# A change to a kernel

A Trainium2 kernel in Tile for eight cores. Each change is traced through the code before it is run; then its result is given, and at the end why.

## The inputs

From the reference program:

~~~python
D_MODEL = 1024
BATCH = 1
SEQ = 256
DEPTH = 1
DEC_BATCH = 1
DEC_SEQ = 512
PAST_LEN = 128
GRID_W = 64
D_MIX = D_MODEL
D_ATTN = D_MIX // 2
D_CONV = D_MIX - D_ATTN
HEAD_DIM = 64
N_HEADS = D_ATTN // HEAD_DIM
NA_ROWS_MAX = 8
NA_COLS = 16
CONV_WIDTH = 31
N_GROUPS = 4
EXPERTS_PER_GROUP = 8
N_EXPERTS = N_GROUPS * EXPERTS_PER_GROUP
TOP_K = 2
D_EXPERT = D_MODEL // 2
MOE_BLOCK = 128
EPS = 1e-6
D_IN = 3 * D_ATTN + 2 * D_CONV
kernel_name = 'hymba_natten_conformer_hmoe_encoder'
_drawn_inputs = setup_float32
def setup_float32(seed: int = 0) -> dict:
    key = jax.random.key(0)
    ks = jax.random.split(key, 24)
    f32 = jnp.float32
    nrm = lambda k, s, sc: jax.random.normal(k, s, f32) * sc
    return {
        'x_prompt': nrm(ks[0], (BATCH, SEQ, D_MODEL), 1.0),
        'x_sample': nrm(ks[1], (DEC_BATCH, DEC_SEQ, D_MODEL), 1.0),
        'norm1_g': 1.0 + nrm(ks[2], (DEPTH, D_MODEL), 0.02),
        'w_in': nrm(ks[3], (DEPTH, D_MODEL, D_IN), D_MODEL ** -0.5),
        'rpb': nrm(ks[4], (DEPTH, N_HEADS, 2 * NA_ROWS_MAX - 1, 2 * NA_COLS - 1), 0.1),
        'attn_out_g': 1.0 + nrm(ks[5], (DEPTH, D_ATTN), 0.02),
        'conv_w': nrm(ks[6], (DEPTH, CONV_WIDTH, D_CONV), CONV_WIDTH ** -0.5),
        'conv_b': nrm(ks[7], (DEPTH, D_CONV), 0.02),
        'conv_ln_g': 1.0 + nrm(ks[8], (DEPTH, D_CONV), 0.02),
        'conv_ln_b': nrm(ks[9], (DEPTH, D_CONV), 0.02),
        'conv_out_g': 1.0 + nrm(ks[10], (DEPTH, D_CONV), 0.02),
        'w_out': nrm(ks[11], (DEPTH, D_MIX, D_MODEL), D_MIX ** -0.5),
        'norm2_g': 1.0 + nrm(ks[12], (DEPTH, D_MODEL), 0.02),
        'w_group': nrm(ks[13], (DEPTH, D_MODEL, N_GROUPS), D_MODEL ** -0.5),
        'b_group': nrm(ks[14], (DEPTH, N_GROUPS), 0.01),
        'w_expert': nrm(ks[15], (DEPTH, N_GROUPS, D_MODEL, EXPERTS_PER_GROUP), D_MODEL ** -0.5),
        'b_expert': nrm(ks[16], (DEPTH, N_GROUPS, EXPERTS_PER_GROUP), 0.01),
        'w_e_gate': nrm(ks[17], (DEPTH, N_EXPERTS, D_MODEL, D_EXPERT), D_MODEL ** -0.5),
        'w_e_up': nrm(ks[18], (DEPTH, N_EXPERTS, D_MODEL, D_EXPERT), D_MODEL ** -0.5),
        'w_e_down': nrm(ks[19], (DEPTH, N_EXPERTS, D_EXPERT, D_MODEL), D_EXPERT ** -0.5),
        'final_g': 1.0 + nrm(ks[20], (D_MODEL,), 0.02),
    }
def setup_float32(seed=0):
    import zlib
    import numpy as np
    out = dict(_drawn_inputs(seed))
    spreads = {}
    factors = {'conv_ln_g': 2.76,
     'conv_out_g': 2.671,
     'b_group': 15.766,
     'b_expert': 15.764,
     'final_g': 8.711,
     'attn_out_g': 4.898,
     'conv_ln_b': 5.516,
     'norm2_g': 3.916}
    for name, (base, spread) in spreads.items():
        noise = np.random.default_rng([zlib.crc32(name.encode()), seed]).standard_normal(out[name].shape)
        drawn = base * np.exp(spread * noise) if base else spread * noise
        out[name] = __import__('jax').numpy.asarray(drawn.astype(out[name].dtype))
    for name, factor in factors.items():
        out[name] = (out[name] * factor).astype(out[name].dtype)
    return out
def setup_inputs():
    return {k: jnp.asarray(v).astype(jnp.bfloat16) for k, v in setup_float32(0).items()}
~~~

## The kernel

This version passes the check below.

~~~python
from contextlib import ExitStack
import numpy as np
import concourse.bass as bass
import concourse.tile as tile
from concourse import mybir
F32 = mybir.dt.float32
F16 = mybir.dt.float16
BF = mybir.dt.bfloat16
I32 = mybir.dt.int32
U32 = mybir.dt.uint32
ALU = mybir.AluOpType
AF = mybir.ActivationFunctionType
AX = mybir.AxisListType
GROUPS = [list(range(8))]
EPS = 1e-6
NEG = -60000.0
CAP = 128
BIG = 1024.0
def input_shard_spec():
    c8 = ("core_a", "core_b", "hbm")
    return {
        "rpb": (None, c8, None, None),
        "conv_w": (None, None, c8),
        "conv_b": (None, c8),
    }
def _consts():
    i = np.arange(128)
    eye = np.eye(128)
    ps = np.zeros((128, 128))
    ps[127 - ((i // 8) % 8 * 16 + i // 64 * 8 + i % 8), i] = 1.0
    pp = np.zeros((128, 128))
    pp[127 - ((i // 8) % 4 * 32 + i // 32 * 8 + i % 8), i] = 1.0
    masks = []
    for t in (0, 1, 3):
        col = 16 * t + 15 - (i % 16)
        cs = np.clip(col - 8, 0, 48)[:, None]
        key = (16 * t - 8 + np.arange(32))[None, :]
        masks.append(np.where((key >= cs) & (key < cs + 16), 0.0, NEG))
    for t in range(2):
        col = 32 * t + 31 - (i % 32)
        cs = np.clip(col - 8, 0, 48)[:, None]
        key = (32 * t - 8 + np.arange(48))[None, :]
        masks.append(np.where((key >= cs) & (key < cs + 16), 0.0, NEG))
    iota = np.broadcast_to(i[None, :], (128, 128))
    tok = ((i // 16) * 96 + i % 16)[:, None] + 16 * np.arange(6)[None, :]
    parts = [
        ("ident", eye), ("idst", np.tile(np.eye(64), (2, 1))), ("perm_s", ps), ("perm_p", pp),
        ("ms0", masks[0]), ("ms1", masks[1]), ("ms2", masks[2]), ("mp0", masks[3]), ("mp1", masks[4]),
        ("iota", iota), ("tri", (i[:, None] < i[None, :]).astype(float)), ("ones", np.ones((128, 128))),
        ("tok", tok - BIG),
    ]
    off, o = {}, 0
    for n, a in parts:
        off[n] = (o, a.shape[1])
        o += a.shape[1]
    return np.concatenate([a for _, a in parts], axis=1).astype(np.float16), off
def kernel(tc, ins, outs):
    nc = tc.nc
    V, S, T, G, Y = nc.vector, nc.scalar, nc.tensor, nc.gpsimd, nc.sync
    x_s, x_p = ins["x_sample"][0], ins["x_prompt"][0]
    out_p, out_s = outs[0][0], outs[1][0]
    cnp, coff = _consts()
    ctx = ExitStack()
    ctx.enter_context(nc.allow_non_contiguous_dma(reason="small parameter vectors"))
    kp = ctx.enter_context(tc.sbuf_pool(name="keep", bufs=1))
    wk = ctx.enter_context(tc.sbuf_pool(name="work", bufs=1))
    dp = ctx.enter_context(tc.tile_pool(name="dram", bufs=1, space=bass.MemoryType.DRAM))
    pst = ExitStack()
    p1 = pst.enter_context(tc.sbuf_pool(name="p1", bufs=1))
    pid_s = S.partition_id()
    pid_y = Y.partition_id()
    cst_d = nc.inline_tensor(cnp, name="cst16")
    cst = kp.tile([128, cnp.shape[1]], F16, name="cst")
    def C(n):
        return cst[:, coff[n][0]:coff[n][0] + coff[n][1]]
    ident, iota, ones16 = C("ident"), C("iota"), C("ones")
    xt = [p1.tile([128, 1024], BF, name=f"x{i}") for i in range(6)]
    xsv = x_s.rearrange("(r a c) f -> a r (c f)", r=8, a=8)
    xpv = x_p.rearrange("(r a c) f -> a r (c f)", r=4, a=8)
    wraw = p1.tile([128, 8, 5, 64], BF, name="wraw")
    wv = ins["w_in"][0].rearrange("(k p) (s c) -> p k s c", p=128, s=5)
    def load_x(i):
        if i < 4:
            for a in range(2):
                Y.dma_start(out=xt[i][64 * a:64 * a + 64], in_=xsv[2 * i + a].rearrange("r (c f) -> r c f", c=8))
        else:
            for a in range(4):
                Y.dma_start(out=xt[i][32 * a:32 * a + 32], in_=xpv[4 * (i - 4) + a].rearrange("r (c f) -> r c f", c=8))
    rp = p1.tile([1, 544], BF, name="rp")
    V.memset(rp[:], 0.0)
    S.dma_start(out=rp[:, 16:481], in_=ins["rpb"][0].rearrange("h a b -> h (a b)"))
    pk = p1.tile([48, 128], BF, name="pk")
    V.memset(pk[:], 0.0)
    cwv = ins["conv_w"][0]
    load_x(0)
    S.dma_start(out=cst[:], in_=cst_d[:, :])
    G.dma_start(out=pk[0:8, :], in_=ins["norm1_g"][0].rearrange("(k p) -> k p", p=128))
    load_x(1)
    S.dma_start(out=wraw[:, :, 0, :], in_=wv[:, :, 0, bass.ds(pid_s * 64, 64)])
    S.dma_start(out=wraw[:, :, 1, :], in_=wv[:, :, 1, bass.ds(pid_s * 64, 64)])
    scr = dp.tile([1, 544], BF, name="scr")
    G.dma_start(out=scr[:], in_=rp[:])
    load_x(2)
    for s in (3, 4):
        S.dma_start(out=wraw[:, :, s, :], in_=wv[:, :, s, bass.ds(pid_s * 64, 64)])
    load_x(3)
    S.dma_start(out=wraw[:, :, 2, :], in_=wv[:, :, 2, bass.ds(pid_s * 64, 64)])
    G.dma_start(out=pk[8:24, 0:64], in_=cwv[0:31:2, :])
    G.dma_start(out=pk[8:23, 64:128], in_=cwv[1:31:2, :])
    G.dma_start(out=pk[24:28, :], in_=ins["conv_out_g"][0].rearrange("(k p) -> k p", p=128))
    G.dma_start(out=pk[28:32, :], in_=ins["attn_out_g"][0].rearrange("(k p) -> k p", p=128))
    load_x(4)
    load_x(5)
    bs = p1.tile([128, 8, 32], BF, name="bs")
    bp = p1.tile([128, 4, 48], BF, name="bp")
    sa = scr[:]
    for r in range(8):
        (S if r % 2 else G).dma_start(out=bs[16 * r:16 * r + 16],
                    in_=bass.AP(sa.tensor, sa.offset + 16 - 8 + 31 * r, [[1, 16], [31, 8], [1, 32]]))
    for r in range(4):
        (S if r % 2 else G).dma_start(out=bp[32 * r:32 * r + 32],
                    in_=bass.AP(sa.tensor, sa.offset + 16 + 4 * 31 - 24 + 31 * r, [[1, 32], [31, 4], [1, 48]]))
    cb = wk.tile([128, 64], BF, name="cb")
    G.dma_start(out=cb[:], in_=ins["conv_b"][:, :].to_broadcast([128, 64]))
    g2k = wk.tile([128, 8], BF, name="g2k")
    wrb = wk.tile([128, 8, 36], BF, name="wrb")
    xo = wk.tile([96, 1024], BF, name="xo")
    lng = wk.tile([96, 512], BF, name="lng")
    lnb = wk.tile([96, 512], BF, name="lnb")
    fg = wk.tile([96, 1024], BF, name="fg")
    g2r = wk.tile([96, 1024], BF, name="g2r")
    rb = wk.tile([96, 36], BF, name="rb")
    G.dma_start(out=lng[:], in_=ins["conv_ln_g"][:, :].to_broadcast([96, 512]))
    G.dma_start(out=lnb[:], in_=ins["conv_ln_b"][:, :].to_broadcast([96, 512]))
    G.dma_start(out=g2k[:], in_=ins["norm2_g"][0].rearrange("(p k) -> p k", k=8))
    G.dma_start(out=wrb[:, :, 0:4], in_=ins["w_group"][0].rearrange("(p k) g -> p k g", k=8))
    for g in range(4):
        G.dma_start(out=wrb[:, :, 4 + 8 * g:12 + 8 * g], in_=ins["w_expert"][0][g].rearrange("(p k) e -> p k e", k=8))
    G.dma_start(out=rb[:, 0:4], in_=ins["b_group"][:, :].to_broadcast([96, 4]))
    G.dma_start(out=rb[:, 4:36], in_=ins["b_expert"][:, :, :].rearrange("l g e -> l (g e)").to_broadcast([96, 32]))
    G.dma_start(out=g2r[:], in_=ins["norm2_g"][:, :].to_broadcast([96, 1024]))
    G.dma_start(out=fg[:], in_=ins["final_g"][:].unsqueeze(0).to_broadcast([96, 1024]))
    Y.dma_start(out=xo[0:64], in_=x_s.rearrange("(t s) f -> t s f", t=4)[:, bass.ds(pid_y * 16, 16), :])
    Y.dma_start(out=xo[64:96], in_=x_p.rearrange("(t s) f -> t s f", t=2)[:, bass.ds(pid_y * 16, 16), :])
    hist = []
    def wload(out, in_):
        d = Y.dma_start(out=out, in_=in_)
        if len(hist) >= 3:
            tc.add_manual_dep(d.ins, hist[-3].ins.name,
                              mybir.DependencyInfo(mybir.DependencyClass.Sync, mybir.DependencyReason.DATA), reason="pace")
        hist.append(d)
    wo_r = wk.tile([128, 8, 1024], BF, name="wo_r")
    wov = ins["w_out"][0].rearrange("(k p) f -> p k f", p=128)
    for h in range(4):
        k0 = (4 + 2 * h) % 8
        wload(wo_r[:, k0:k0 + 2, :], wov[:, k0:k0 + 2, :])
    wg, wu, wd = [], [], []
    for g in range(4):
        e = bass.ds(pid_y + 8 * g, 1)
        for lst, key, kk in ((wg, "w_e_gate", 8), (wu, "w_e_up", 8), (wd, "w_e_down", 4)):
            a = kp.tile([128, kk, 4096 // kk], BF, name=f"{key}{g}")
            src = ins[key][0][e].rearrange("e (k p) f -> p (e k) f", p=128)
            for h in range(2):
                wload(a[:, kk // 2 * h:kk // 2 * (h + 1), :], src[:, kk // 2 * h:kk // 2 * (h + 1), :])
            lst.append(a)
    mhalf = kp.tile([128, 1], F32, name="mhalf")
    G.memset(mhalf[:], -0.5)
    onesb = kp.tile([128, 1], F16, name="onesb")
    G.memset(onesb[:], 1.0)
    zz = p1.tile([128, 832], F16, name="zz")
    G.memset(zz[:], 0.0)
    ident32 = kp.tile([128, 128], F32, name="ident32")
    identb = kp.tile([128, 128], BF, name="identb")
    zero = wk.tile([128, 1024], BF, name="zero")
    G.memset(zero[:], 0.0)
    accD = dp.tile([768, 1024], BF, name="accD")
    HD = dp.tile([768, 1024], BF, name="HD")
    junkw = kp.tile([128, 1], F32, name="junkw")
    def rpow(dst, src, mul, pool, tag, n=96):
        t = pool.tile([n, 1], F32, name=f"rp{tag}", bufs=2)
        V.tensor_scalar(t[:], src, mul, EPS, ALU.mult, ALU.add)
        G.tensor_tensor(dst, t[:], mhalf[0:n], ALU.pow)
    hT = p1.tile([128, 8, 768], F16, name="hT")
    wf = wraw[:].bitcast(F16)
    send_a = wk.tile([64, 8, 96], F16, name="send_a")
    send_c = wk.tile([128, 6, 64], F16, name="send_c")
    with tc.psum_pool(name="ps1", bufs=1) as ps:
        pkp = ps.tile([128, 48], BF, name="tp", bufs=2)
        V.tensor_copy(identb[:], ident)
        T.transpose(pkp[:], pk[:], identb[0:48, 0:48])
        pkt = kp.tile([128, 48], F32, name="pkt")
        V.tensor_copy(pkt[:], pkp[:])
        for s in (0, 1, 3, 4, 2):
            for k in range(8):
                (G if k % 2 else V).tensor_scalar(wf[:, k, s], wraw[:, k, s], pkt[:, k:k + 1], None, ALU.mult)
        for i in range(6):
            ss = p1.tile([128, 1], F32, name="ss", bufs=2)
            junk = p1.tile([128, 1024], BF, name="junk", bufs=1)
            S.activation(junk[:], xt[i][:], AF.Square, accum_out=ss[:])
            rs = p1.tile([128, 1], F32, name="rs", bufs=2)
            rpow(rs[:], ss[:], 1.0 / 1024, p1, "x", 128)
            xn = p1.tile([128, 1024], F16, name="xn", bufs=2)
            V.tensor_scalar(xn[:], xt[i][:], rs[:], None, ALU.mult)
            tp = ps.tile([128, 8, 128], F16, name="tp", bufs=2)
            for k in range(8):
                T.transpose(tp[:, k, :], xn[:, 128 * k:128 * k + 128], ident)
            V.tensor_copy(hT[:, :, 128 * i:128 * i + 128], tp[:])
        cwh = p1.tile([128, 16], F16, name="cwh")
        G.tensor_scalar(cwh[:], pkt[:, 8:24], 0.5, None, ALU.mult)
        dg = p1.tile([128, 16, 64], F16, name="dg")
        G.tensor_tensor(dg[:], C("idst").unsqueeze(1).to_broadcast([128, 16, 64]),
                        cwh[:].unsqueeze(2).to_broadcast([128, 16, 64]), ALU.mult)
        bm_s, bm_p = [], []
        for n in range(3):
            t = p1.tile([128, 8, 32], F16, name=f"bms{n}")
            G.tensor_tensor(t[:], bs[:], C(f"ms{n}").unsqueeze(1).to_broadcast([128, 8, 32]), ALU.add)
            bm_s.append(t)
        for n in range(2):
            t = p1.tile([128, 4, 48], F16, name=f"bmp{n}")
            G.tensor_tensor(t[:], bp[:], C(f"mp{n}").unsqueeze(1).to_broadcast([128, 4, 48]), ALU.add)
            bm_p.append(t)
        qT = p1.tile([64, 768], F16, name="qT")
        kT = p1.tile([64, 768], F16, name="kT")
        zzs = zz[:, 0:542]
        zzp = zz[:, 544:832]
        for j in range(3):
            o, n = 256 * j, 256
            pq = ps.tile([128, 512], F32, name="mm", bufs=4)
            for k in range(8):
                T.matmul(pq[:, 0:n], wf[:, k, 0:2, :], hT[:, k, o:o + n], start=(k == 0), stop=(k == 7))
            V.tensor_scalar(qT[:, o:o + n], pq[0:64, 0:n], 0.125, None, ALU.mult)
            S.copy(kT[:, o:o + n], pq[64:128, 0:n])
            pz = ps.tile([128, 512], F32, name="mm", bufs=4)
            na = 4 if j < 2 else 8
            nr = 8 if j < 2 else 4
            for k in range(8):
                T.matmul(pz[:, 0:n], wf[:, k, 3:5, :], hT[:, k, o:o + n].rearrange("p (a r c) -> p r a c", a=na, c=8),
                         start=(k == 0), stop=(k == 7))
            th = p1.tile([64, 256], F32, name="th", bufs=2)
            S.activation(th[:], pz[64:128, 0:n], AF.Tanh, scale=0.5)
            w = 8 * na
            for half, d in ((0, 15), (64, 14)):
                zo = d + (32 * j if j < 2 else 544)
                dst = zz[half:half + 64, zo:zo + 64 * (nr - 1) + w]
                dst = bass.AP(dst.tensor, dst.offset, [list(dst.ap[0]), [64, nr], [1, w]])
                V.scalar_tensor_tensor(dst, th[:].rearrange("p (r c) -> p r c", r=nr), 1.0,
                                       pz[0:64, 0:n].rearrange("p (r c) -> p r c", r=nr), ALU.add, ALU.mult)
        pc = ps.tile([128, 6, 64], F32, name="mm", bufs=4)
        for t in range(6):
            o = 128 * t if t < 4 else 544 + 128 * (t - 4)
            for i in range(16):
                T.matmul(pc[:, t, :], zz[:, o + 2 * i:o + 2 * i + 128], dg[:, i, :], start=(i == 0), stop=(i == 15))
        V.tensor_tensor(send_c[:], pc[:], cb[:].unsqueeze(1).to_broadcast([128, 6, 64]), ALU.add)
        pv = ps.tile([128, 8, 64], F32, name="mm", bufs=4)
        vt = p1.tile([128, 8, 64], F16, name="vt")
        blocks = {}
        spec = [("s", 8, 24), ("s", 24, 40), ("s", 40, 56), ("s", 0, 8), ("s", 56, 64), ("p", 24, 40), ("p", 0, 24), ("p", 40, 64)]
        for b, (w, c0, c1) in enumerate(spec):
            nr = 8 if w == "s" else 4
            m = nr * (c1 - c0)
            o = (0 if w == "s" else 512) + nr * c0
            blocks[(w, c0, c1)] = (b, m)
            for k in range(8):
                T.matmul(pv[0:m, b, :], hT[:, k, o:o + m], wf[:, k, 2, :], start=(k == 0), stop=(k == 7))
        S.copy(vt[:, 0:3, :], pv[:, 0:3, :])
        S.copy(vt[0:64, 3:6, :], pv[0:64, 3:6, :])
        S.copy(vt[0:96, 6:8, :], pv[0:96, 6:8, :])
        sav = send_a[:].rearrange("p (r i) (t q) -> p t r i q", r=2, t=6)
        jobs = []
        for i in range(4):
            bl = [[("s", 0, 8), ("s", 8, 24)], [("s", 8, 24), ("s", 24, 40)], [("s", 24, 40), ("s", 40, 56)], [("s", 40, 56), ("s", 56, 64)]][i]
            jobs.append(("s", i, qT[:, 128 * i:128 * i + 128], kT[:, 0:512], 8, 16 * i - 8, bm_s[(0, 1, 1, 2)[i]], bl))
        for i in range(2):
            bl = [[("p", 0, 24), ("p", 24, 40)], [("p", 24, 40), ("p", 40, 64)]][i]
            jobs.append(("p", i, qT[:, 512 + 128 * i:640 + 128 * i], kT[:, 512:768], 4, 32 * i - 8, bm_p[i], bl))
        for (w, i, q, kk, nr, base, bm, bl) in jobs:
            lo, hi = bl[0][1], bl[1][2]
            nk = hi - lo
            a0 = lo - base
            sc = ps.tile([128, nr * nk], F32, name="mm", bufs=4)
            T.matmul(sc[:], C("perm_" + w), bm[:, :, a0:a0 + nk].rearrange("p r (a c) -> p a r c", c=8), start=True, stop=False)
            T.matmul(sc[:], q, kk[:, nr * lo:nr * hi], start=False, stop=True)
            nm = p1.tile([128, 1], F32, name="nm", bufs=2)
            V.tensor_reduce(nm[:], sc[:], AX.X, ALU.max, negate=True)
            pp = p1.tile([128, nr * nk], F16, name=f"pp{w}{nk}", bufs=2)
            rsum = p1.tile([128, 1], F32, name="rsum", bufs=2)
            S.activation(pp[:], sc[:], AF.Exp, bias=nm[:], accum_out=rsum[:])
            rr = p1.tile([128, 1], F32, name="rr", bufs=2)
            V.reciprocal(rr[:], rsum[:])
            pn = p1.tile([128, nr * nk], F16, name=f"pn{w}{nk}", bufs=2)
            V.tensor_scalar(pn[:], pp[:], rr[:], None, ALU.mult)
            pt = ps.tile([128, 2, 128], F16, name="tp", bufs=2)
            ptb = p1.tile([128, 2, 128], F16, name="ptb", bufs=2)
            ot = ps.tile([64, 128], F32, name="ot", bufs=2)
            for n, key in enumerate(bl):
                b, m = blocks[key]
                T.transpose(pt[0:m, n, :], pn[:, nr * (key[1] - lo):nr * (key[2] - lo)], ident)
                (S.copy if n else V.tensor_copy)(ptb[0:m, n, :], pt[0:m, n, :])
                T.matmul(ot[:], vt[0:m, b, :], ptb[0:m, n, :].rearrange("p (a r c) -> p r a c", r=nr, c=8), start=(n == 0), stop=(n == 1))
            if w == "s":
                V.tensor_copy(sav[:, 0:4, :, i, :], ot[:].rearrange("p (t r q) -> p t r q", t=4, r=2))
            else:
                ov = ot[:].rearrange("p (t r c q) -> p t r c q", t=2, r=2, c=2)
                for r in range(2):
                    (V.tensor_copy if r else S.copy)(sav[:, 4:6, r, 2 * i:2 * i + 2, :], ov[:, :, r])
    ra8 = wk.tile([64, 8, 96], F16, name="ra8")
    ra = wk.tile([128, 4, 96], F16, name="ra")
    rc = wk.tile([96, 8, 64], F16, name="rc")
    with tc.collective(replica_groups=GROUPS, shared_outs=[rc[:]], sems=1) as cc:
        n2 = cc.remote_dma_broadcast_einops(rc[:], send_c[:], remote_sem=cc.sems[0],
                                            rearrange="R (S q) t f -> S (t q) R f", sizes={"q": 16, "t": 6})
        cc.wait_inc(cc.sems[0], n2, acquire=[rc[:]])
    with tc.collective(replica_groups=GROUPS, shared_outs=[ra8[:]], sems=1) as cc:
        n1 = cc.remote_dma_broadcast_einops(ra8[:], send_a[:], remote_sem=cc.sems[0], rearrange="R p S f -> S p R f")
        cc.wait_inc(cc.sems[0], n1, acquire=[ra8[:]])
    pst.close()
    mid = ExitStack()
    pa = mid.enter_context(tc.sbuf_pool(name="pa", bufs=1))
    p2 = pst.enter_context(tc.sbuf_pool(name="p2", bufs=1))
    V.tensor_copy(ident32[:], ident)
    wo = wo_r[:].bitcast(F16)
    for k in range(8):
        G.tensor_scalar(wo[:, k], wo_r[:, k], pkt[:, (28 + k if k < 4 else 20 + k):(29 + k if k < 4 else 21 + k)], None, ALU.mult)
    g2f = wk.tile([128, 8], F32, name="g2f")
    G.tensor_copy(g2f[:], g2k[:])
    wr = wk.tile([128, 8, 36], F32, name="wr")
    G.tensor_tensor(wr[:], wrb[:], g2f[:].unsqueeze(2).to_broadcast([128, 8, 36]), ALU.mult)
    y = pa.tile([96, 1024], F32, name="y")
    hb = pa.tile([96, 1024], BF, name="hb")
    info = wk.tile([96, 8, 4], F16, name="info")
    with tc.psum_pool(name="ps2", bufs=1) as ps:
        rcf = rc[:].rearrange("p a b -> p (a b)")
        st = p2.tile([96, 6], F32, name="st")
        V.bn_stats(st[:], rcf)
        mv = p2.tile([96, 2], F32, name="mv")
        V.bn_aggr(mv[:], st[:])
        rsd = p2.tile([96, 1], F32, name="rsd")
        rpow(rsd[:], mv[:, 1:2], 1.0, p2, "c")
        c1 = p2.tile([96, 512], F16, name="c1")
        V.tensor_scalar(c1[:], rcf, mv[:, 0:1], rsd[:], ALU.subtract, ALU.mult)
        c2 = p2.tile([96, 512], F32, name="c2")
        V.tensor_tensor(c2[:], c1[:], lng[:], ALU.mult)
        c3 = p2.tile([96, 512], F32, name="c3")
        V.tensor_tensor(c3[:], c2[:], lnb[:], ALU.add)
        c4 = p2.tile([96, 512], F32, name="c4")
        S.activation(c4[:], c3[:], AF.Tanh, scale=0.5)
        c5 = p2.tile([96, 512], F32, name="c5")
        sc4 = p2.tile([96, 1], F32, name="sc4")
        V.scalar_tensor_tensor(c5[:], c4[:], 1.0, c3[:], ALU.add, ALU.mult)
        S.activation(c4[:], c5[:], AF.Square, accum_out=sc4[:])
        s_c = p2.tile([96, 1], F32, name="s_c")
        rpow(s_c[:], sc4[:], 1.0 / 2048, p2, "c")
        c6 = p2.tile([96, 512], F16, name="c6")
        V.tensor_scalar(c6[:], c5[:], s_c[:], 0.5, ALU.mult, ALU.mult)
        ctp = ps.tile([128, 4, 96], F16, name="ctp")
        for k in range(4):
            T.transpose(ctp[:, k, :], c6[:, 128 * k:128 * k + 128], ident[0:96, 0:96])
        cT = p2.tile([128, 4, 96], F16, name="cT")
        V.tensor_copy(cT[:], ctp[:])
        for h in range(2):
            hs = slice(512 * h, 512 * h + 512)
            pm = ps.tile([96, 512], F32, name="pm", bufs=2)
            for k in range(4):
                T.matmul(pm[:], cT[:, k, :], wo[:, 4 + k, hs], start=(k == 0), stop=(k == 3))
            V.tensor_tensor(y[:, hs], pm[:], xo[:, hs], ALU.add)
        V.tensor_copy(ra[0:64], ra8[:, 0:8:2, :])
        V.tensor_copy(ra[64:128], ra8[:, 1:8:2, :])
        asq = p2.tile([128, 4, 96], F16, name="asq")
        S.activation(asq[:], ra[:], AF.Square)
        pss = ps.tile([96, 1], F32, name="pss", bufs=1)
        for r in range(4):
            T.matmul(pss[:], asq[:, r, :], onesb[:], start=(r == 0), stop=(r == 3))
        s_a = p2.tile([96, 1], F32, name="s_a")
        rpow(s_a[:], pss[:], 1.0 / 512, p2, "a")
        yss = p2.tile([96, 2], F32, name="yss")
        yT = p2.tile([128, 8, 96], F32, name="yT")
        for h in range(2):
            hs = slice(512 * h, 512 * h + 512)
            pm = ps.tile([96, 512], F32, name="pm", bufs=2)
            for r in range(4):
                T.matmul(pm[:], ra[:, r, :], wo[:, r, hs], start=(r == 0), stop=(r == 3))
            V.scalar_tensor_tensor(y[:, hs], pm[:], s_a[:], y[:, hs], ALU.mult, ALU.add)
            jy = p2.tile([96, 512], F32, name="jy", bufs=1)
            S.activation(jy[:], y[:, hs], AF.Square, accum_out=yss[:, h:h + 1])
        ysum = p2.tile([96, 1], F32, name="ysum")
        V.tensor_tensor(ysum[:], yss[:, 0:1], yss[:, 1:2], ALU.add)
        r2 = wk.tile([96, 1], F32, name="r2")
        rpow(r2[:], ysum[:], 1.0 / 1024, p2, "y")
        V.scalar_tensor_tensor(hb[:], y[:], r2[:], g2r[:], ALU.mult, ALU.mult)
        for h in range(2):
            yp = ps.tile([128, 4, 96], F32, name="yp", bufs=2)
            for k in range(4):
                T.transpose(yp[:, k, :], y[:, bass.ds(4 * h + k, 128, step=8)], ident32[0:96, 0:96])
            S.copy(yT[:, 4 * h:4 * h + 4, :], yp[:])
        pl = ps.tile([96, 36], F32, name="pl")
        for k in range(8):
            T.matmul(pl[:], yT[:, k, :], wr[:, k, :], start=(k == 0), stop=(k == 7))
        L = p2.tile([96, 36], F32, name="L")
        V.scalar_tensor_tensor(L[:], pl[:], r2[:], rb[:], ALU.mult, ALU.add)
    ngm = p2.tile([96, 1], F32, name="ngm")
    V.tensor_reduce(ngm[:], L[:, 0:4], AX.X, ALU.max, negate=True)
    ge = p2.tile([96, 4], F32, name="ge")
    gs = p2.tile([96, 1], F32, name="gs")
    S.activation(ge[:], L[:, 0:4], AF.Exp, bias=ngm[:], accum_out=gs[:])
    pen = p2.tile([96, 4], F32, name="pen")
    V.tensor_scalar(pen[:], L[:, 0:4], ngm[:], 0.0, ALU.add, ALU.is_lt)
    em = p2.tile([96, 4, 8], F32, name="em")
    V.scalar_tensor_tensor(em[:], pen[:].unsqueeze(2).to_broadcast([96, 4, 8]), -1e30,
                           L[:, 4:36].rearrange("p (g e) -> p g e", g=4), ALU.mult, ALU.add)
    emf = em[:].rearrange("p g e -> p (g e)")
    top = p2.tile([96, 8], F32, name="top")
    V.max(top[:], emf)
    nv1 = p2.tile([96, 1], F32, name="nv1")
    V.tensor_scalar(nv1[:], top[:, 0:1], -1.0, None, ALU.mult)
    ee = p2.tile([96, 32], F32, name="ee")
    S.activation(ee[:], emf, AF.Exp, bias=nv1[:])
    gsel = p2.tile([96, 32], F32, name="gsel")
    den = p2.tile([96, 1], F32, name="den")
    V.scalar_tensor_tensor(gsel[:], emf, top[:, 1:2], ee[:], ALU.is_ge, ALU.mult, accum_out=den[:])
    dd = p2.tile([96, 1], F32, name="dd")
    V.tensor_scalar(dd[:], den[:], gs[:], None, ALU.mult)
    coef = p2.tile([96, 1], F32, name="coef")
    V.reciprocal(coef[:], dd[:])
    V.tensor_scalar(info[:].rearrange("p s g -> p g s"), gsel[:].rearrange("p (g s) -> p g s", g=4),
                    coef[:], None, ALU.mult)
    rt = wk.tile([128, 6, 4], F16, name="rt")
    with tc.collective(replica_groups=GROUPS, shared_outs=[HD[:], rt[:]], sems=2) as cc:
        n1 = cc.remote_dma_broadcast_einops(HD[:], hb[:], remote_sem=cc.sems[0], repeat="R p f -> S (R p) f")
        n2 = cc.remote_dma_broadcast_einops(rt[:], info[:], remote_sem=cc.sems[1],
                                            rearrange="R (t q) S f -> S (R q) t f", sizes={"q": 16, "t": 6})
        cc.wait_inc(cc.sems[1], n2, acquire=[rt[:]])
        cc.wait_inc(cc.sems[0], n1, acquire=[HD[:]])
    pst.close()
    p3 = pst.enter_context(tc.sbuf_pool(name="p3", bufs=1))
    for t in range(6):
        (S if t % 2 else G).dma_start(out=accD[128 * t:128 * t + 128, :], in_=zero[:])
    m16 = p3.tile([128, 6, 4], F16, name="m16")
    V.tensor_scalar(m16[:], rt[:], 0.0, None, ALU.is_gt)
    posm = p3.tile([128, 6, 4], F32, name="posm")
    cnt = p3.tile([128, 4], F32, name="cnt")
    ti = p3.tile([128, 6, 4, 2], F16, name="ti")
    V.tensor_copy(ti[:, :, :, 0], C("tok").unsqueeze(2).to_broadcast([128, 6, 4]))
    V.tensor_copy(ti[:, :, :, 1], rt[:])
    def ffn(ps, g, xcol, ydst, gate, nb=2):
        pg = ps.tile([128, 4, 128], F32, name="pg", bufs=nb)
        pu = ps.tile([128, 4, 128], F32, name="pu", bufs=nb)
        for f in range(4):
            for dst, w in ((pg, wg[g]), (pu, wu[g])):
                for k in range(8):
                    T.matmul(dst[:, f, :], w[:, k, 128 * f:128 * f + 128], xcol(k), start=(k == 0), stop=(k == 7))
        sg = p3.tile([128, 4, 128], F32, name="sgl", bufs=nb)
        S.activation(sg[:], pg[:], AF.Silu)
        hid = p3.tile([128, 4, 128], BF, name="hid", bufs=nb)
        V.tensor_tensor(hid[:], sg[:], pu[:], ALU.mult)
        for h in range(2):
            py = ps.tile([128, 512], F32, name="py", bufs=2)
            for f in range(4):
                T.matmul(py[:], hid[:, f, :], wd[g][:, f, 512 * h:512 * h + 512], start=(f == 0), stop=(f == 3))
            if h:
                S.activation(ydst[:, 512 * h:512 * h + 512], py[:], AF.Copy, scale=gate)
            else:
                V.tensor_scalar(ydst[:, 512 * h:512 * h + 512], py[:], gate, None, ALU.mult)
    def tile_round(ps, g, nb=2):
        sel = p3.tile([128, 6, CAP], F16, name="sel", bufs=nb)
        for t in range(6):
            V.tensor_scalar(sel[:, t, :], iota, posm[:, t, g:g + 1], None, ALU.is_equal)
        pi = ps.tile([128, 2], F32, name="sm", bufs=1)
        for t in range(6):
            T.matmul(pi[:], sel[:, t, :], ti[:, t, g, :], start=(t == 0), stop=(t == 5))
        idx = p3.tile([128, 1], U32, name=f"idx{nb}", bufs=4)
        V.tensor_scalar(idx[:], pi[:, 0:1], BIG, None, ALU.add)
        gate = p3.tile([128, 1], F32, name=f"gate{nb}", bufs=4)
        V.tensor_copy(gate[:], pi[:, 1:2])
        xr = p3.tile([128, 1024], BF, name=f"xr{nb}", bufs=4)
        G.memset(xr[:], 0.0)
        G.indirect_dma_start(xr[:], None, HD[:], bass.IndirectOffsetOnAxis(ap=idx[:], axis=0),
                             bounds_check=767, oob_is_err=False)
        tp = ps.tile([128, 8, 128], BF, name="tp", bufs=1)
        for k in range(8):
            T.transpose(tp[:, k, :], xr[:, 128 * k:128 * k + 128], identb[:])
        xg = p3.tile([128, 8, 128], BF, name="xg", bufs=nb)
        V.tensor_copy(xg[:], tp[:])
        yb = p3.tile([128, 1024], BF, name="yb", bufs=nb)
        ffn(ps, g, lambda k: xg[:, k, :], yb, gate[:], nb)
        G.indirect_dma_start(accD[:], bass.IndirectOffsetOnAxis(ap=idx[:], axis=0), yb[:], None,
                             bounds_check=767, oob_is_err=False)
    S.activation(junkw[:], mhalf[:], AF.Silu)
    with tc.psum_pool(name="ps3", bufs=1) as ps:
        pp_ = ps.tile([128, 6, 4], F32, name="sm", bufs=1)
        T.matmul(pp_[:], C("tri"), m16[:], start=True, stop=False, skip_group_check=True)
        for t in range(5):
            T.matmul(pp_[:, t + 1:6, :], ones16, m16[:, t, :].unsqueeze(1).to_broadcast([128, 5 - t, 4]),
                     start=False, stop=(t == 4), skip_group_check=True)
        V.scalar_tensor_tensor(posm[:], pp_[:], 1.0, m16[:], ALU.add, ALU.mult)
        V.tensor_scalar(posm[:], posm[:], -1.0, None, ALU.add)
        pcn = ps.tile([128, 4], F32, name="sm", bufs=1)
        for t in range(6):
            T.matmul(pcn[:], ones16, m16[:, t, :], start=(t == 0), stop=(t == 5))
        V.tensor_copy(cnt[:], pcn[:])
        for g in range(4):
            tile_round(ps, g)
    xr = p3.tile([128, 4], F32, name="xrnd")
    V.tensor_scalar(xr[:], cnt[:], float(CAP), None, ALU.is_gt)
    for j in range(2, 6):
        V.scalar_tensor_tensor(xr[:], cnt[:], float(CAP * j), xr[:], ALU.is_gt, ALU.add)
    xi = p3.tile([1, 5], I32, name="xi")
    V.tensor_copy(xi[:, 0:4], xr[0:1, :])
    xm = p3.tile([1, 1], F32, name="xm")
    V.tensor_reduce(xm[:], xr[0:1, :], AX.X, ALU.max)
    V.tensor_copy(xi[:, 4:5], xm[:])
    over = nc.values_load(xi[0:1, 4:5], min_val=0, max_val=5)
    with tc.If(over > 0):
        for g in range(4):
            n = nc.values_load(xi[0:1, g:g + 1], min_val=0, max_val=5)
            with tc.For_i(0, n):
                V.tensor_scalar(posm[:, :, g], posm[:, :, g], -float(CAP), None, ALU.add)
                with tc.psum_pool(name=f"psx{g}", bufs=1) as ps:
                    tile_round(ps, g)
    pst.close()
    p4 = pst.enter_context(tc.sbuf_pool(name="p4", bufs=1))
    rcv = p4.tile([96, 8, 1024], BF, name="rcv")
    with tc.collective(replica_groups=GROUPS, shared_outs=[rcv[:]], sems=1) as cc:
        n1 = cc.remote_dma_broadcast_einops(rcv[:], accD[:], remote_sem=cc.sems[0],
                                            rearrange="R (S p) f -> S p R f", sizes={"S": 8})
        cc.wait_inc(cc.sems[0], n1, acquire=[rcv[:]])
    z = p4.tile([96, 1024], F32, name="z")
    zss = p4.tile([96, 2], F32, name="zss")
    with tc.psum_pool(name="ps5", bufs=1) as ps:
        for h in range(2):
            hs = slice(512 * h, 512 * h + 512)
            pz = ps.tile([96, 512], F32, name="pz", bufs=2)
            for r in range(8):
                T.matmul(pz[:], identb[0:96, 0:96], rcv[:, r, hs], start=(r == 0), stop=(r == 7))
            V.tensor_tensor(z[:, hs], pz[:], y[:, hs], ALU.add)
            jz = p4.tile([96, 512], F32, name="jz", bufs=2)
            S.activation(jz[:], z[:, hs], AF.Square, accum_out=zss[:, h:h + 1])
    zsum = p4.tile([96, 1], F32, name="zsum")
    V.tensor_tensor(zsum[:], zss[:, 0:1], zss[:, 1:2], ALU.add)
    r3 = p4.tile([96, 1], F32, name="r3")
    rpow(r3[:], zsum[:], 1.0 / 1024, p4, "z")
    o = p4.tile([96, 1024], BF, name="o")
    V.scalar_tensor_tensor(o[:], z[:], r3[:], fg[:], ALU.mult, ALU.mult)
    oall = p4.tile([96, 8, 1024], BF, name="oall")
    with tc.collective(replica_groups=GROUPS, shared_outs=[oall[:]], sems=1) as cc:
        n1 = cc.remote_dma_broadcast_einops(oall[:], o[:], remote_sem=cc.sems[0], repeat="R p f -> S p R f")
        cc.wait_inc(cc.sems[0], n1, acquire=[oall[:]])
    for t in range(6):
        dst = out_s if t < 4 else out_p
        tt = t if t < 4 else t - 4
        (Y if t % 2 else S).dma_start(
            out=dst[128 * tt:128 * tt + 128, :].rearrange("(r q) f -> q r f", r=8), in_=oall[16 * t:16 * t + 16])
    pst.close()
    mid.close()
    ctx.close()
~~~

## The check

Each version is built for the chip and then run in the instruction-level simulator with its race detector on. The run must end, and the outputs must be finite and agree with the reference within bounds. A version can fail by a data race, a semaphore race, a deadlock, NaN or inf, wrong values, a read of memory that it has not written, or a refusal by the build. The simulator fills memory that was never written with NaN and refuses most reads of bytes that still belong to an earlier tile. Tile gives a tile its slot at its first write; tiles of one tag take their slots in the order in which the code first writes them, while other ready work may be reordered; a deadlock over slots is found when the kernel is built.

## Change 1, to the kernel above

~~~diff
--- before.py
+++ after.py
@@ -75,73 +75,73 @@
         return cst[:, coff[n][0]:coff[n][0] + coff[n][1]]
     ident, iota, ones16 = C("ident"), C("iota"), C("ones")
     xt = [p1.tile([128, 1024], BF, name=f"x{i}") for i in range(6)]
-    xsv = x_s.rearrange("(r a c) f -> a r (c f)", r=8, a=8)
-    xpv = x_p.rearrange("(r a c) f -> a r (c f)", r=4, a=8)
     wraw = p1.tile([128, 8, 5, 64], BF, name="wraw")
     wv = ins["w_in"][0].rearrange("(k p) (s c) -> p k s c", p=128, s=5)
     def load_x(i):
         if i < 4:
-            for a in range(2):
-                Y.dma_start(out=xt[i][64 * a:64 * a + 64], in_=xsv[2 * i + a].rearrange("r (c f) -> r c f", c=8))
+            src = x_s.rearrange("(r i c) f -> i r c f", r=8, i=4)[i]
         else:
-            for a in range(4):
-                Y.dma_start(out=xt[i][32 * a:32 * a + 32], in_=xpv[4 * (i - 4) + a].rearrange("r (c f) -> r c f", c=8))
-    rp = p1.tile([1, 544], BF, name="rp")
+            src = x_p.rearrange("(r i c) f -> i r c f", r=4, i=2)[i - 4]
+        Y.dma_start(out=xt[i][:], in_=src)
+    def load_w(s):
+        S.dma_start(out=wraw[:, :, s, :], in_=wv[:, :, s, bass.ds(pid_s * 64, 64)])
+    rp = p1.tile([15, 80], BF, name="rp")
     V.memset(rp[:], 0.0)
-    S.dma_start(out=rp[:, 16:481], in_=ins["rpb"][0].rearrange("h a b -> h (a b)"))
     pk = p1.tile([48, 128], BF, name="pk")
     V.memset(pk[:], 0.0)
     cwv = ins["conv_w"][0]
     load_x(0)
-    S.dma_start(out=cst[:], in_=cst_d[:, :])
+    S.dma_start(out=rp[:, 24:55], in_=ins["rpb"][0][0])
     G.dma_start(out=pk[0:8, :], in_=ins["norm1_g"][0].rearrange("(k p) -> k p", p=128))
-    load_x(1)
-    S.dma_start(out=wraw[:, :, 0, :], in_=wv[:, :, 0, bass.ds(pid_s * 64, 64)])
-    S.dma_start(out=wraw[:, :, 1, :], in_=wv[:, :, 1, bass.ds(pid_s * 64, 64)])
-    scr = dp.tile([1, 544], BF, name="scr")
-    G.dma_start(out=scr[:], in_=rp[:])
-    load_x(2)
-    for s in (3, 4):
-        S.dma_start(out=wraw[:, :, s, :], in_=wv[:, :, s, bass.ds(pid_s * 64, 64)])
-    load_x(3)
-    S.dma_start(out=wraw[:, :, 2, :], in_=wv[:, :, 2, bass.ds(pid_s * 64, 64)])
     G.dma_start(out=pk[8:24, 0:64], in_=cwv[0:31:2, :])
     G.dma_start(out=pk[8:23, 64:128], in_=cwv[1:31:2, :])
     G.dma_start(out=pk[24:28, :], in_=ins["conv_out_g"][0].rearrange("(k p) -> k p", p=128))
     G.dma_start(out=pk[28:32, :], in_=ins["attn_out_g"][0].rearrange("(k p) -> k p", p=128))
+    S.dma_start(out=cst[:], in_=cst_d[:, :])
+    load_w(0)
+    load_x(1)
+    load_w(1)
+    load_x(2)
+    load_w(3)
+    load_x(3)
+    load_w(4)
+    scr_s = dp.tile([15, 16, 32], BF, name="scr_s")
+    scr_p = dp.tile([7, 32, 48], BF, name="scr_p")
+    G.dma_start(out=scr_s[:], in_=bass.AP(rp[:].tensor, rp[:].offset + 16, [list(rp[:].ap[0]), [1, 16], [1, 32]]))
+    rq = rp[4:11, :]
+    G.dma_start(out=scr_p[:], in_=bass.AP(rq.tensor, rq.offset, [list(rq.ap[0]), [1, 32], [1, 48]]))
     load_x(4)
+    load_w(2)
     load_x(5)
     bs = p1.tile([128, 8, 32], BF, name="bs")
     bp = p1.tile([128, 4, 48], BF, name="bp")
-    sa = scr[:]
-    for r in range(8):
-        (S if r % 2 else G).dma_start(out=bs[16 * r:16 * r + 16],
-                    in_=bass.AP(sa.tensor, sa.offset + 16 - 8 + 31 * r, [[1, 16], [31, 8], [1, 32]]))
-    for r in range(4):
-        (S if r % 2 else G).dma_start(out=bp[32 * r:32 * r + 32],
-                    in_=bass.AP(sa.tensor, sa.offset + 16 + 4 * 31 - 24 + 31 * r, [[1, 32], [31, 4], [1, 48]]))
+    sa = scr_s[:]
+    Y.dma_start(out=bs[:], in_=bass.AP(sa.tensor, sa.offset, [[32, 128], [512, 8], [1, 32]]))
+    sa = scr_p[:]
+    Y.dma_start(out=bp[:], in_=bass.AP(sa.tensor, sa.offset, [[48, 128], [1536, 4], [1, 48]]))
     cb = wk.tile([128, 64], BF, name="cb")
-    G.dma_start(out=cb[:], in_=ins["conv_b"][:, :].to_broadcast([128, 64]))
+    Y.dma_start(out=cb[:], in_=ins["conv_b"][:, :].to_broadcast([128, 64]))
     g2k = wk.tile([128, 8], BF, name="g2k")
-    wrb = wk.tile([128, 8, 36], BF, name="wrb")
+    wrb = wk.tile([128, 288], BF, name="wrb")
     xo = wk.tile([96, 1024], BF, name="xo")
     lng = wk.tile([96, 512], BF, name="lng")
     lnb = wk.tile([96, 512], BF, name="lnb")
     fg = wk.tile([96, 1024], BF, name="fg")
     g2r = wk.tile([96, 1024], BF, name="g2r")
     rb = wk.tile([96, 36], BF, name="rb")
-    G.dma_start(out=lng[:], in_=ins["conv_ln_g"][:, :].to_broadcast([96, 512]))
-    G.dma_start(out=lnb[:], in_=ins["conv_ln_b"][:, :].to_broadcast([96, 512]))
-    G.dma_start(out=g2k[:], in_=ins["norm2_g"][0].rearrange("(p k) -> p k", k=8))
-    G.dma_start(out=wrb[:, :, 0:4], in_=ins["w_group"][0].rearrange("(p k) g -> p k g", k=8))
-    for g in range(4):
-        G.dma_start(out=wrb[:, :, 4 + 8 * g:12 + 8 * g], in_=ins["w_expert"][0][g].rearrange("(p k) e -> p k e", k=8))
-    G.dma_start(out=rb[:, 0:4], in_=ins["b_group"][:, :].to_broadcast([96, 4]))
-    G.dma_start(out=rb[:, 4:36], in_=ins["b_expert"][:, :, :].rearrange("l g e -> l (g e)").to_broadcast([96, 32]))
-    G.dma_start(out=g2r[:], in_=ins["norm2_g"][:, :].to_broadcast([96, 1024]))
-    G.dma_start(out=fg[:], in_=ins["final_g"][:].unsqueeze(0).to_broadcast([96, 1024]))
+    Y.dma_start(out=lng[:], in_=ins["conv_ln_g"][:, :].to_broadcast([96, 512]))
+    Y.dma_start(out=lnb[:], in_=ins["conv_ln_b"][:, :].to_broadcast([96, 512]))
     Y.dma_start(out=xo[0:64], in_=x_s.rearrange("(t s) f -> t s f", t=4)[:, bass.ds(pid_y * 16, 16), :])
     Y.dma_start(out=xo[64:96], in_=x_p.rearrange("(t s) f -> t s f", t=2)[:, bass.ds(pid_y * 16, 16), :])
+    def late_params():
+        Y.dma_start(out=g2k[:], in_=ins["norm2_g"][0].rearrange("(p k) -> p k", k=8))
+        Y.dma_start(out=wrb[:, 0:32], in_=ins["w_group"][0].rearrange("(p k) g -> p (k g)", k=8))
+        Y.dma_start(out=wrb[:, 32:288].rearrange("p (g x) -> p g x", g=4),
+                    in_=ins["w_expert"][0].rearrange("g (p k) e -> p g (k e)", k=8))
+        Y.dma_start(out=rb[:, 0:4], in_=ins["b_group"][:, :].to_broadcast([96, 4]))
+        Y.dma_start(out=rb[:, 4:36], in_=ins["b_expert"][:, :, :].rearrange("l g e -> l (g e)").to_broadcast([96, 32]))
+        Y.dma_start(out=g2r[:], in_=ins["norm2_g"][:, :].to_broadcast([96, 1024]))
+        Y.dma_start(out=fg[:], in_=ins["final_g"][:].unsqueeze(0).to_broadcast([96, 1024]))
     hist = []
     def wload(out, in_):
         d = Y.dma_start(out=out, in_=in_)
@@ -154,6 +154,11 @@
     for h in range(4):
         k0 = (4 + 2 * h) % 8
         wload(wo_r[:, k0:k0 + 2, :], wov[:, k0:k0 + 2, :])
+    late_params()
+    zero = wk.tile([128, 1024], BF, name="zero")
+    V.memset(zero[:], 0.0)
+    accD = dp.tile([768, 1024], BF, name="accD")
+    HD = dp.tile([768, 1024], BF, name="HD")
     wg, wu, wd = [], [], []
     for g in range(4):
         e = bass.ds(pid_y + 8 * g, 1)
@@ -163,6 +168,10 @@
             for h in range(2):
                 wload(a[:, kk // 2 * h:kk // 2 * (h + 1), :], src[:, kk // 2 * h:kk // 2 * (h + 1), :])
             lst.append(a)
+        if g == 1:
+            for t in range(3):
+                wload(accD[256 * t:256 * t + 256, :].rearrange("(t p) f -> p t f", t=2),
+                      zero[:].unsqueeze(1).to_broadcast([128, 2, 1024]))
     mhalf = kp.tile([128, 1], F32, name="mhalf")
     G.memset(mhalf[:], -0.5)
     onesb = kp.tile([128, 1], F16, name="onesb")
@@ -171,10 +180,9 @@
     G.memset(zz[:], 0.0)
     ident32 = kp.tile([128, 128], F32, name="ident32")
     identb = kp.tile([128, 128], BF, name="identb")
-    zero = wk.tile([128, 1024], BF, name="zero")
-    G.memset(zero[:], 0.0)
-    accD = dp.tile([768, 1024], BF, name="accD")
-    HD = dp.tile([768, 1024], BF, name="HD")
+    xrow = [kp.tile([128, 1024], BF, name=f"xrow{g}") for g in range(4)]
+    for g in range(4):
+        G.memset(xrow[g][:], 0.0)
     junkw = kp.tile([128, 1], F32, name="junkw")
     def rpow(dst, src, mul, pool, tag, n=96):
         t = pool.tile([n, 1], F32, name=f"rp{tag}", bufs=2)
@@ -191,8 +199,7 @@
         pkt = kp.tile([128, 48], F32, name="pkt")
         V.tensor_copy(pkt[:], pkp[:])
         for s in (0, 1, 3, 4, 2):
-            for k in range(8):
-                (G if k % 2 else V).tensor_scalar(wf[:, k, s], wraw[:, k, s], pkt[:, k:k + 1], None, ALU.mult)
+            (G if s == 2 else V).tensor_tensor(wf[:, :, s], wraw[:, :, s], pkt[:, 0:8].unsqueeze(2).to_broadcast([128, 8, 64]), ALU.mult)
         for i in range(6):
             ss = p1.tile([128, 1], F32, name="ss", bufs=2)
             junk = p1.tile([128, 1024], BF, name="junk", bufs=1)
@@ -203,7 +210,8 @@
             V.tensor_scalar(xn[:], xt[i][:], rs[:], None, ALU.mult)
             tp = ps.tile([128, 8, 128], F16, name="tp", bufs=2)
             for k in range(8):
-                T.transpose(tp[:, k, :], xn[:, 128 * k:128 * k + 128], ident)
+                T.transpose(tp[:, k, :].rearrange("p (a r c) -> p r a c", r=8 if i < 4 else 4, c=8),
+                            xn[:, 128 * k:128 * k + 128], ident)
             V.tensor_copy(hT[:, :, 128 * i:128 * i + 128], tp[:])
         cwh = p1.tile([128, 16], F16, name="cwh")
         G.tensor_scalar(cwh[:], pkt[:, 8:24], 0.5, None, ALU.mult)
@@ -320,11 +328,15 @@
     V.tensor_copy(ident32[:], ident)
     wo = wo_r[:].bitcast(F16)
     for k in range(8):
-        G.tensor_scalar(wo[:, k], wo_r[:, k], pkt[:, (28 + k if k < 4 else 20 + k):(29 + k if k < 4 else 21 + k)], None, ALU.mult)
+        V.tensor_scalar(wo[:, k], wo_r[:, k], pkt[:, (28 + k if k < 4 else 20 + k):(29 + k if k < 4 else 21 + k)], None, ALU.mult)
     g2f = wk.tile([128, 8], F32, name="g2f")
     G.tensor_copy(g2f[:], g2k[:])
     wr = wk.tile([128, 8, 36], F32, name="wr")
-    G.tensor_tensor(wr[:], wrb[:], g2f[:].unsqueeze(2).to_broadcast([128, 8, 36]), ALU.mult)
+    G.tensor_tensor(wr[:, :, 0:4], wrb[:, 0:32].rearrange("p (k g) -> p k g", k=8),
+                    g2f[:].unsqueeze(2).to_broadcast([128, 8, 4]), ALU.mult)
+    for g in range(4):
+        G.tensor_tensor(wr[:, :, 4 + 8 * g:12 + 8 * g], wrb[:, 32 + 64 * g:96 + 64 * g].rearrange("p (k e) -> p k e", k=8),
+                        g2f[:].unsqueeze(2).to_broadcast([128, 8, 8]), ALU.mult)
     y = pa.tile([96, 1024], F32, name="y")
     hb = pa.tile([96, 1024], BF, name="hb")
     info = wk.tile([96, 8, 4], F16, name="info")
@@ -423,6 +435,7 @@
     V.reciprocal(coef[:], dd[:])
     V.tensor_scalar(info[:].rearrange("p s g -> p g s"), gsel[:].rearrange("p (g s) -> p g s", g=4),
                     coef[:], None, ALU.mult)
+    S.activation(junkw[0:96], coef[:], AF.Silu)
     rt = wk.tile([128, 6, 4], F16, name="rt")
     with tc.collective(replica_groups=GROUPS, shared_outs=[HD[:], rt[:]], sems=2) as cc:
         n1 = cc.remote_dma_broadcast_einops(HD[:], hb[:], remote_sem=cc.sems[0], repeat="R p f -> S (R p) f")
@@ -432,8 +445,6 @@
         cc.wait_inc(cc.sems[0], n1, acquire=[HD[:]])
     pst.close()
     p3 = pst.enter_context(tc.sbuf_pool(name="p3", bufs=1))
-    for t in range(6):
-        (S if t % 2 else G).dma_start(out=accD[128 * t:128 * t + 128, :], in_=zero[:])
     m16 = p3.tile([128, 6, 4], F16, name="m16")
     V.tensor_scalar(m16[:], rt[:], 0.0, None, ALU.is_gt)
     posm = p3.tile([128, 6, 4], F32, name="posm")
@@ -441,13 +452,19 @@
     ti = p3.tile([128, 6, 4, 2], F16, name="ti")
     V.tensor_copy(ti[:, :, :, 0], C("tok").unsqueeze(2).to_broadcast([128, 6, 4]))
     V.tensor_copy(ti[:, :, :, 1], rt[:])
-    def ffn(ps, g, xcol, ydst, gate, nb=2):
-        pg = ps.tile([128, 4, 128], F32, name="pg", bufs=nb)
-        pu = ps.tile([128, 4, 128], F32, name="pu", bufs=nb)
+    sr = [T.shape_register(g) for g in range(4)]
+    ci = p3.tile([1, 4], I32, name="ci")
+    def load_n(g):
+        n = nc.values_load(ci[0:1, g:g + 1], engines=[mybir.EngineType.PE], min_val=1, max_val=CAP)
+        T.move_shape([sr[g]], [[(1, n)]])
+    def ffn(ps, g, xcol, ydst, gate, acc, nb=2):
+        pg, pu = acc
+        load_n(g)
         for f in range(4):
             for dst, w in ((pg, wg[g]), (pu, wu[g])):
                 for k in range(8):
-                    T.matmul(dst[:, f, :], w[:, k, 128 * f:128 * f + 128], xcol(k), start=(k == 0), stop=(k == 7))
+                    T.matmul(dst[:, f, :].shape_from_register(sr[g]), w[:, k, 128 * f:128 * f + 128], xcol(k).shape_from_register(sr[g]),
+                             start=(k == 0), stop=(k == 7))
         sg = p3.tile([128, 4, 128], F32, name="sgl", bufs=nb)
         S.activation(sg[:], pg[:], AF.Silu)
         hid = p3.tile([128, 4, 128], BF, name="hid", bufs=nb)
@@ -460,7 +477,14 @@
                 S.activation(ydst[:, 512 * h:512 * h + 512], py[:], AF.Copy, scale=gate)
             else:
                 V.tensor_scalar(ydst[:, 512 * h:512 * h + 512], py[:], gate, None, ALU.mult)
-    def tile_round(ps, g, nb=2):
+    def hidden_banks(ps, n):
+        r = []
+        for i in range(n):
+            r.append((ps.tile([128, 4, 128], F32, name=f"pg{i}"), ps.tile([128, 4, 128], F32, name=f"pu{i}")))
+            for b in r[-1]:
+                V.memset(b[:], 0.0)
+        return r
+    def tile_round(ps, g, acc, nb=2):
         sel = p3.tile([128, 6, CAP], F16, name="sel", bufs=nb)
         for t in range(6):
             V.tensor_scalar(sel[:, t, :], iota, posm[:, t, g:g + 1], None, ALU.is_equal)
@@ -471,8 +495,7 @@
         V.tensor_scalar(idx[:], pi[:, 0:1], BIG, None, ALU.add)
         gate = p3.tile([128, 1], F32, name=f"gate{nb}", bufs=4)
         V.tensor_copy(gate[:], pi[:, 1:2])
-        xr = p3.tile([128, 1024], BF, name=f"xr{nb}", bufs=4)
-        G.memset(xr[:], 0.0)
+        xr = xrow[g]
         G.indirect_dma_start(xr[:], None, HD[:], bass.IndirectOffsetOnAxis(ap=idx[:], axis=0),
                              bounds_check=767, oob_is_err=False)
         tp = ps.tile([128, 8, 128], BF, name="tp", bufs=1)
@@ -481,11 +504,11 @@
         xg = p3.tile([128, 8, 128], BF, name="xg", bufs=nb)
         V.tensor_copy(xg[:], tp[:])
         yb = p3.tile([128, 1024], BF, name="yb", bufs=nb)
-        ffn(ps, g, lambda k: xg[:, k, :], yb, gate[:], nb)
+        ffn(ps, g, lambda k: xg[:, k, :], yb, gate[:], acc, nb)
         G.indirect_dma_start(accD[:], bass.IndirectOffsetOnAxis(ap=idx[:], axis=0), yb[:], None,
                              bounds_check=767, oob_is_err=False)
-    S.activation(junkw[:], mhalf[:], AF.Silu)
     with tc.psum_pool(name="ps3", bufs=1) as ps:
+        banks = hidden_banks(ps, 2)
         pp_ = ps.tile([128, 6, 4], F32, name="sm", bufs=1)
         T.matmul(pp_[:], C("tri"), m16[:], start=True, stop=False, skip_group_check=True)
         for t in range(5):
@@ -497,8 +520,9 @@
         for t in range(6):
             T.matmul(pcn[:], ones16, m16[:, t, :], start=(t == 0), stop=(t == 5))
         V.tensor_copy(cnt[:], pcn[:])
+        V.tensor_scalar(ci[:], cnt[0:1, :], 1.0, float(CAP), ALU.max, ALU.min)
         for g in range(4):
-            tile_round(ps, g)
+            tile_round(ps, g, banks[g % 2])
     xr = p3.tile([128, 4], F32, name="xrnd")
     V.tensor_scalar(xr[:], cnt[:], float(CAP), None, ALU.is_gt)
     for j in range(2, 6):
@@ -514,8 +538,10 @@
             n = nc.values_load(xi[0:1, g:g + 1], min_val=0, max_val=5)
             with tc.For_i(0, n):
                 V.tensor_scalar(posm[:, :, g], posm[:, :, g], -float(CAP), None, ALU.add)
+                V.tensor_scalar(cnt[0:1, g:g + 1], cnt[0:1, g:g + 1], -float(CAP), None, ALU.add)
+                V.tensor_scalar(ci[:, g:g + 1], cnt[0:1, g:g + 1], 1.0, float(CAP), ALU.max, ALU.min)
                 with tc.psum_pool(name=f"psx{g}", bufs=1) as ps:
-                    tile_round(ps, g)
+                    tile_round(ps, g, hidden_banks(ps, 1)[0])
     pst.close()
     p4 = pst.enter_context(tc.sbuf_pool(name="p4", bufs=1))
     rcv = p4.tile([96, 8, 1024], BF, name="rcv")
~~~

### Trace

**Step 1. The hunks in order.**
- `load_x`: one DMA per `xt[i]`, in a new row order.
- `rp` becomes [15, 80]. `scr` becomes `scr_s` [15,16,32] and `scr_p` [7,32,48]. `bs` and `bp` are each read by one DMA.
- Parameter loads move to queue `Y`. `wrb` becomes [128, 288], and `late_params` is new.
- `zero` and `accD` move earlier, with zeroing of `accD` inside the weight loop.
- `xrow`: four keep tiles, memset once by `G`.
- Weight scaling: one tensor_tensor per `s`.
- The `xn` transposes write through a permuted output.
- `wo` scaling goes to `V`. `wr` is built in five pieces.
- The `Silu` warm-up moves to before the collective and reads `coef`.
- `accD` zeroing in `p3` is removed. `sr` and `ci` are new, and the gate/up matmuls take a register shape.
- `hidden_banks`: `pg0`, `pu0`, `pg1`, `pu1` in PSUM, memset.
- `tile_round` takes `acc` and `xrow[g]`. The overflow loop also updates `cnt` and `ci`.

**Step 2. Does the new row order still give the old `hT`?** Before, sample tile i put token r·64+(2i+a)·8+c on partition 64a+8r+c. The new source `"(r i c) f -> i r c f"` has c' = 0..15, so partition 16r+c' with c' = 8a+c. The transpose output `"p (a r c) -> p r a c"` with r=8, c=8 has a=2. Input row 16r+8a+c therefore lands at column 64a+8r+c. For r=0, a=1, c=0, partition 16 goes to column 64; for r=7, a=1, c=7, 127 goes to 127. For the prompt, r=4, c'=32 and a=4: row 32r+8a+c goes to column 32a+8r+c, the old order. The two agree.

**Step 3. Is a permuted fp16 transpose output legal in PSUM?** The Trainium skill's PSUM page says a transpose of 2-byte elements writes pairs as 4-byte words, and misplaces elements under a stepped output or odd runs. Here the innermost run is 8 elements at unit step, starting at multiples of 8 elements, which is 16 bytes. Every pair is an aligned word, so each element lands at its own address. The pattern is a partition dim plus three free dims.

**Step 4. Is the bias the same?** Old `bs[16r+p, a, c]` read rpb row r+a, index p+c−8. New `rp[:, 24:55]` holds index 0 at column 24. `scr_s[row,p,c]` = `rp[row, 16+p+c]`, index p+c−8. The read `[[32,128],[512,8],[1,32]]` gives 32(16r+p)+512a+c, which is row r+a; its largest is 7+7=14, the last of 15.

For `bp`, the old index was p+c−24 in row 4+r+a. `rq = rp[4:11]` from column 0 gives the same index. The read `[[48,128],[1536,4],[1,48]]` gives row r+a ≤ 6 of seven. Largest columns are 16+15+31=62 and 31+47=78, both under 80. Positions outside the 31 hold memset zeros instead of a neighbouring row's values. Every such key lies outside the window, where `NEG` is added.

Repeated source elements are allowed; destinations are named once. The later dims step inside one partition's row and stay within it, so the SBUF access-pattern warning does not apply.

**Step 5. Parameters on `Y`.** `wrb[:, 0:32]` holds (k g), and `wrb[:, 32+64g:96+64g]` holds (k e). The five `wr` products read exactly those under the same splits, writing columns 0:4 and 4+8g:12+8g, up to 36. `late_params()` is called before those reads. `bs` waits for `scr_s`, which waits for `rp`, loaded on `S`; nothing on that path waits for a later `Y` transfer, so no cycle forms.

**Step 6. Weight scaling.** `wf[:, :, s]` is [128,8,64] over the same bytes as its input, both two bytes wide, and `pkt[:, 0:8]` broadcasts along 64. Element positions coincide. Both inputs start at partition 0.

**Step 7. `accD` zeroing.** Trips t=0,1,2 cover rows 0–255, 256–511 and 512–767, all 768. `V.memset(zero[:], 0.0)` stands before them. The scatters come later and name the same DRAM tile, so the tracked write-after-write orders them.

**Step 8. Space.** Keep grows 8192 bytes. Keep is about 109.6 thousand bytes, work 34.4 thousand and p1 55.6 thousand: 199,680 against about 208 KiB. p3 loses the old 8192-byte `xr` tag. PSUM in `ps3`: four hidden banks, `sm` 1, `tp` 1, `py` 2, exactly eight. `psx` takes six after `ps3` closes.

**Step 9. Can columns past n in `pg`/`pu` be unwritten?** Matmuls now write n columns, yet `S.activation(sg[:], pg[:], AF.Silu)` reads 128. For g=0 and 1, `V.memset(b[:], 0.0)` wrote them. For g=2 and 3, `banks[g % 2]` holds g=0's or 1's finite sums. `start=True` on each f clears written bits over the bank, but not data, and each group of eight k ends before the next f in that bank starts. So the bits of a finished f are not needed again. Stale columns stay finite.

**Step 10. Do stale columns reach the result?** Token column j becomes row j of `py`. Rows j ≥ cnt have no selected token, so `pi` is 0: gate 0, idx 1024, beyond `bounds_check=767`. They are multiplied by zero and not scattered.

**Step 11. Is n right?** `cnt` is the sum of `m16`, and `posm` numbers selected tokens 0..cnt−1. With cnt 48, columns 0–47 are computed; with cnt 0, n=1 and column 0 is gated off; with cnt 200, n=128. In the overflow loop `posm` and `cnt` both drop 128, giving 72. `xr` and `xi` were computed from `cnt` before the loop, so round counts do not change.

**Step 12. Is `ci` and the register ordered?** `ci` is written from `cnt` before `tile_round`, and `load_n(g)` comes before the matmuls of that g. Each g has its own `sr[g]`, so no other expert's count overwrites it; in the loop the back edge is a full barrier. How the builder records the dependency of a matmul on `move_shape` is not printed; both sit on the tensor queue in code order, and `ci` is ready earlier than `xg`. No fault follows from the printed lines.

**Step 13. `xrow`.** `G.memset(xrow[g][:], 0.0)` writes all four before any gather, so out-of-bounds rows read zeros, or in overflow rounds older finite rows that step 10 discards. `junkw[0:96]` and `coef` have matching 96 rows, and `coef` is written just before.

**Step 14. Weighing.** No layout, bound or space fault was found. The riskiest access is the full read of `pg`/`pu` after partial register-shaped writes; `V.memset(b[:], 0.0)` closes it. What remains is the unseen shape-register handling and the builder's acceptance of a four-dimensional transpose output. The forecast is that the version passes.

Verdict before the run: it passes the check (chance of passing: 80 in 100).

### Result

The version passed the check.

## Why change 1 passed

A near version read memory that it had not written, or went out of bounds:

~~~text
concourse.bass_interp.WorkerFailure: Worker process crashed during simulation: 1 (exit code 1), 2 (exit code 1), 3 (exit code 1), 4 (exit code 1), 5 (exit code 1), 6 (exit code 1), 7 (exit code 1), 8 (exit code 1)
Worker 1 raised RuntimeError: Attempt to read data for psum tensor pg_1265 (id: 59) accessed memory that's potentially conflicting with
- pg_999 (line 461, id: 47)
(The other workers' errors are in this exception's `raised`, and on stderr.)
~~~

From that version to this one (the hunks that bear on the fault; one other is left out):

~~~diff
--- before.py
+++ after.py
@@ -458,10 +458,6 @@
         n = nc.values_load(ci[0:1, g:g + 1], engines=[mybir.EngineType.PE], min_val=1, max_val=CAP)
         T.move_shape([sr[g]], [[(1, n)]])
-    def ffn(ps, g, xcol, ydst, gate, nb=2, clean=False):
-        pg = ps.tile([128, 4, 128], F32, name="pg", bufs=nb)
-        pu = ps.tile([128, 4, 128], F32, name="pu", bufs=nb)
-        if clean:
-            V.memset(pg[:], 0.0)
-            V.memset(pu[:], 0.0)
+    def ffn(ps, g, xcol, ydst, gate, acc, nb=2):
+        pg, pu = acc
         load_n(g)
         for f in range(4):
@@ -482,5 +478,12 @@
             else:
                 V.tensor_scalar(ydst[:, 512 * h:512 * h + 512], py[:], gate, None, ALU.mult)
-    def tile_round(ps, g, nb=2, clean=False):
+    def hidden_banks(ps, n):
+        r = []
+        for i in range(n):
+            r.append((ps.tile([128, 4, 128], F32, name=f"pg{i}"), ps.tile([128, 4, 128], F32, name=f"pu{i}")))
+            for b in r[-1]:
+                V.memset(b[:], 0.0)
+        return r
+    def tile_round(ps, g, acc, nb=2):
         sel = p3.tile([128, 6, CAP], F16, name="sel", bufs=nb)
         for t in range(6):
@@ -502,8 +505,9 @@
         V.tensor_copy(xg[:], tp[:])
         yb = p3.tile([128, 1024], BF, name="yb", bufs=nb)
-        ffn(ps, g, lambda k: xg[:, k, :], yb, gate[:], nb, clean)
+        ffn(ps, g, lambda k: xg[:, k, :], yb, gate[:], acc, nb)
         G.indirect_dma_start(accD[:], bass.IndirectOffsetOnAxis(ap=idx[:], axis=0), yb[:], None,
                              bounds_check=767, oob_is_err=False)
     with tc.psum_pool(name="ps3", bufs=1) as ps:
+        banks = hidden_banks(ps, 2)
         pp_ = ps.tile([128, 6, 4], F32, name="sm", bufs=1)
         T.matmul(pp_[:], C("tri"), m16[:], start=True, stop=False, skip_group_check=True)
@@ -519,5 +523,5 @@
         V.tensor_scalar(ci[:], cnt[0:1, :], 1.0, float(CAP), ALU.max, ALU.min)
         for g in range(4):
-            tile_round(ps, g, 2, g < 2)
+            tile_round(ps, g, banks[g % 2])
     xr = p3.tile([128, 4], F32, name="xrnd")
     V.tensor_scalar(xr[:], cnt[:], float(CAP), None, ALU.is_gt)
~~~

The weak place is the full-width read after a partial write. Gate and up matmuls now write only n columns through `.shape_from_register(sr[g])`, n between 1 and 128, while `S.activation(sg[:], pg[:], AF.Silu)` reads all 128 of each f.

The near version took a new `pg`/`pu` tile each call, `bufs=nb` with nb 2, and in the four rounds under `ps3` zeroed only when `g < 2`. The third and fourth calls got reused slots and wrote n columns, so the remaining bytes still belonged to an earlier tile. The message says that: a read of `pg_1265` conflicts with `pg_999`. It names neither expert nor instruction; likely this is g=2 reading g=0's slot.

Here `hidden_banks(ps, 2)` creates two pairs once, `V.memset(b[:], 0.0)` writes every byte, and `banks[g % 2]` reuses the same tiles, so older sums belong to the tile being read. These columns are harmless: rows from cnt upward have gate 0 and index 1024, beyond `bounds_check=767`. The ownership rule is the simulator's, stated under "The check" and shown by the message; the PSUM page adds that `first_mm` clears bits, not data.

The trace in hindsight. Step 9 decided it, with step 10: it asked whether columns past n were unwritten and closed that with the memset and `banks[g % 2]`. One worked number in step 2 is false: for r=0, a=1, c=0 the input row 16r+8a+c is 8, not 16, and it is row 8 that goes to column 64, while row 16 (r=1, a=0, c=0) goes to column 8. The general formula there is right, so the step's conclusion stands. Recounted: row 127 to column 127 in step 2, read columns 62 and 78, eight banks in `ps3`, six in `psx`, and 72 left from 200 all hold.

Step 12 rested on unseen builder behaviour for the dependency on `move_shape`; the run shows no race or wrong value in the simulator. The builder's acceptance of the permuted transpose output is settled too. Neither was run on a chip. Whether this input ever enters the overflow loop is not printed, so that path may be not run.

To carry over. When matmuls are narrowed to a runtime width but a later instruction still reads the full PSUM tile, check that each newly allocated tile, including those taking a reused slot, is fully written before that read.
